# A change to a kernel

A Trainium2 kernel in raw Bass. Each change is traced through the code before it is run; then its result is given, and at the end why.

## The inputs

From the reference program:

~~~python
D_MODEL = 1024
BATCH = 1
SEQ = 512
DEPTH = 1
DEC_BATCH = 8
DEC_SEQ = 1
PAST_LEN = 2048
PAGE_SIZE = 128
N_META = 16
GLA_HEADS = 4
GLA_DK = 64
GLA_DV = 128
GLA_LOWRANK = 16
GLA_GATE_TAU = 16.0
GLA_CHUNK = 64
SWA_HEADS = 8
SWA_KV_HEADS = 2
SWA_HEAD_DIM = 64
SWA_GROUP = SWA_HEADS // SWA_KV_HEADS
WINDOW = 128
SWA_BLOCK = 128
NUM_BUCKETS = 32
MAX_DISTANCE = 128
N_EXPERTS = 32
TOP_K = 4
D_FF = 1024
SWIGLU_ALPHA = 1.702
SWIGLU_LIMIT = 7.0
MOE_BLOCK = 128
RMS_EPS = 1e-6
GLA_QK = GLA_HEADS * GLA_DK
GLA_V = GLA_HEADS * GLA_DV
SWA_Q = SWA_HEADS * SWA_HEAD_DIM
SWA_KV = SWA_KV_HEADS * SWA_HEAD_DIM
MIX_WIDTH = GLA_V + SWA_Q
IN_SIZES = (GLA_QK, GLA_QK, GLA_V, GLA_V, GLA_LOWRANK, SWA_Q, SWA_KV, SWA_KV)
D_IN = GLA_QK * 2 + GLA_V * 2 + GLA_LOWRANK + SWA_Q + SWA_KV * 2
kernel_name = "hymba_gla_swa_sink_moe_step"
_drawn_inputs = setup_inputs
def setup_inputs(seed: int = 0) -> dict:
    key = jax.random.key(seed)
    ks = iter(jax.random.split(key, 32))
    f32 = jnp.float32
    def nrm(shape, scale=1.0):
        return jax.random.normal(next(ks), shape, f32) * scale
    def gain(shape):
        return 1.0 + nrm(shape, 0.1)
    return {
        "x_prompt": nrm((BATCH, SEQ, D_MODEL)),
        "x_sample": nrm((DEC_BATCH, DEC_SEQ, D_MODEL)),
        "state_gla": nrm((DEPTH, DEC_BATCH, GLA_HEADS, GLA_DK, GLA_DV)),
        "cache_swa_k": nrm((DEPTH, DEC_BATCH, WINDOW, SWA_KV_HEADS, SWA_HEAD_DIM)),
        "cache_swa_v": nrm((DEPTH, DEC_BATCH, WINDOW, SWA_KV_HEADS, SWA_HEAD_DIM)),
        "meta_tokens": nrm((N_META, D_MODEL)),
        "rel_bias_table": nrm((NUM_BUCKETS, SWA_HEADS), 0.5),
        "g_mix": gain((DEPTH, D_MODEL)),
        "w_in": nrm((DEPTH, D_MODEL, D_IN), D_MODEL ** -0.5),
        "w_a_up": nrm((DEPTH, GLA_LOWRANK, GLA_QK), GLA_LOWRANK ** -0.5),
        "b_a": nrm((DEPTH, GLA_QK), 0.1),
        "g_gla_out": gain((DEPTH, GLA_DV)),
        "g_swa_out": gain((DEPTH, SWA_Q)),
        "attn_sinks": nrm((DEPTH, SWA_HEADS), 0.5),
        "w_out": nrm((DEPTH, MIX_WIDTH, D_MODEL), MIX_WIDTH ** -0.5),
        "g_ffn": gain((DEPTH, D_MODEL)),
        "w_router": nrm((DEPTH, D_MODEL, N_EXPERTS), D_MODEL ** -0.5),
        "b_router": nrm((DEPTH, N_EXPERTS), 0.01),
        "w_up": nrm((DEPTH, N_EXPERTS, D_MODEL, 2 * D_FF), D_MODEL ** -0.5),
        "b_up": nrm((DEPTH, N_EXPERTS, 2 * D_FF), 0.01),
        "w_down": nrm((DEPTH, N_EXPERTS, D_FF, D_MODEL), D_FF ** -0.5),
        "b_down": nrm((DEPTH, N_EXPERTS, D_MODEL), 0.01),
        "g_final": gain((D_MODEL,)),
    }
def setup_inputs(seed=0):
    import zlib
    import numpy as np
    out = dict(_drawn_inputs(seed))
    spreads = {}
    factors = {'attn_sinks': 8.0, 'b_up': 8.0, 'b_down': 8.0}
    for name, (base, spread) in spreads.items():
        noise = np.random.default_rng([zlib.crc32(name.encode()), seed]).standard_normal(out[name].shape)
        drawn = base * np.exp(spread * noise) if base else spread * noise
        out[name] = jnp.asarray(drawn.astype(out[name].dtype))
    for name, factor in factors.items():
        out[name] = (out[name] * factor).astype(out[name].dtype)
    return out
~~~

## The kernel

This version passes the check below. Parts that the changes do not touch are left out, as marked.

~~~python
import math
from contextlib import ExitStack
import concourse.bass as bass
from concourse import mybir
F32 = mybir.dt.float32
F32R = mybir.dt.float32r
BF16 = mybir.dt.bfloat16
I32 = mybir.dt.int32
U32 = mybir.dt.uint32
ALU = mybir.AluOpType
ACT = mybir.ActivationFunctionType
AX = mybir.AxisListType.X
P = 128
D = 1024
KT = D // P
SEQ, META, NS = 512, 16, 8
SMALL = META + NS
PT = SEQ // P
NTILE = PT + 1
T = SMALL + SEQ
HALF = T // 2
TOK = SEQ + NS
GH, DK, DV, LOWRANK, CHUNK = 4, 64, 128, 16, 64
QH, KVH, HD, WIN = 8, 2, 64, 128
NE, TOPK, FF = 32, 4, 1024
ALPHA, LIMIT, EPS, TAU = 1.702, 7.0, 1e-6, 16.0
# ... lines 27 to 36 left out
MAXBLK = NE + TOK * TOPK // SUB + 1
EARLY_TILES = PT
BLKS = MAXBLK + 3
# ... lines 40 to 42 left out
UNIT = 2048
COLS = D // 2 // 32
UPU, DNU = 8, 4
# ... lines 46 to 50 left out
NVEC = 2 * KT + 2
SLOT = [9, 11, 10, 5, 6, 0, 1, 2, 3, 4, 7, 8]
def moe_layer(nc, x_prompt, x_sample, state_gla, cache_k, cache_v, meta, bias_tab, g_mix, w_in, w_a_up, b_a,
# ... lines 54 to 62 left out
    with ExitStack() as ctx:
# ... lines 64 to 82 left out
        ident = keep("ident", [P, P])
# ... lines 84 to 102 left out
        R = Region(RAW0, SPL0)
        raw = R("raw", [P, UPB, UNIT])
        R = Region(SPL0, SPL0 + KT * T * 4)
# ... lines 106 to 114 left out
        R = Region(SPL0 + KT * T * 4, GV0)
# ... lines 116 to 132 left out
        R.at = max(R.at, ahead_at + AHEAD * UNIT * 4)
# ... lines 134 to 146 left out
        R = Region(RAW0, SPL0)
# ... lines 148 to 154 left out
        R = Region(SPL0, KEEP0)
# ... lines 156 to 166 left out
        B = Region(gla0 + 3 * 2 * T * 4, R.at)
# ... lines 168 to 175 left out
        B = Region(R.at, R.at + NTILE * KVH * HD * 4)
        own_pos_k = B("own_pos_k", [P, NTILE, TOPK, NE])
        lst = Region(R.at, B.at)("lst", [P, 3, BLKS])
        sv = R("sv", [P, NTILE, KVH * HD])
        B = Region(R.at, R.at + NS * 2 * DV * 4)
# ... lines 181 to 189 left out
        g_mixT, g_outT, b_aT = vecT[:, 0:KT], vecT[:, KT:2 * KT], vecT[:, 2 * KT:NVEC]
        b_col = R("b_col", [P, 1])
        sum_ident = R("sum_ident", [P, NE])
        vec_rows = R("vec_rows", [NVEC, P])
        stat = R("stat", [P, 16])
        sink_bc = R("sink_bc", [P, QH])
        sink_col = R("sink_col", [QH, 1])
        row_ok = R("row_ok", [SMALL, 1])
# ... lines 198 to 204 stand in the diff
        hot_sb = R("hot_sb", [BUCKETS, WIN])
        bias_s = R("bias_s", [QH, WIN])
        at_block.append(Region(chunk_at, R.at)("at_block3", [P, NTILE, BLKS]))
        norm = R("norm", [P, 48])
        soft = R("soft", [P, 4, QH])
# ... lines 210 to 214 left out
        B = Region(SPL0, SPL0 + KT * T * 4)
        a_gla = B("a_gla", [P, GH, P])
        B.at += UPU * SUB * 4
        blk_diag = B("blk_diag", [BLKS, 3, BLKS])
        lg_parts = B("lg_parts", [P, P])
        tables_at = B.at
        B = Region(gla0, gla0 + 3 * 2 * T * 4)
# ... lines 222 to 226 left out
        B = Region(RAW0, w_ab_end)
        w_out_sb = B("w_out_sb", [P, KT, D])
        xr = B("xr", [P, D])
        B = Region(w_c0, x_at)
        probs = B("probs", [P, QH, 2 * P])
        pT = B("pT", [P, 4, 4, P])
# ... lines 233 to 238 stand in the diff
        o_s = nc.alloc_sbuf_tensor_at("o_s", [QH, NS, P], F32, offset=base + x_at)
        sig_small = nc.alloc_sbuf_tensor_at("sig_small", [SMALL, GH * DV], F32, offset=base + x_at)
        B = Region(x_at + D * 4, SPL0)
# ... lines 242 to 251 left out
        mix_small = nc.alloc_sbuf_tensor_at("mix_small", [P, D], F32, offset=base + RAW0 + 11 * UNIT * 4)
        q_swa = B("q_swa", [P, NS, QH])
        var_small = B("var_small", [SMALL, D // 2])
        B = Region(tables_at, SPL0 + KT * T * 4)
# ... lines 256 to 274 left out
        ps = ctx.enter_context(nc.psum_tensor("ps", [P, 8, 512], F32))
        ld_x = [sem(f"ld_x{t}") for t in range(NTILE)]
        ld_win = [sem(f"ld_win_{c}") for c in "abcd"]
        ld_tables, ld_gmix, ld_small, ld_biases = sem("ld_tables"), sem("ld_gmix"), sem("ld_small"), sem("ld_biases")
        cols_made = sem("cols_made")
        ld_wout, ld_sample, ld_new_rows, ld_attn = sem("ld_wout"), sem("ld_sample"), sem("ld_new_rows"), sem("ld_attn")
# ... lines 281 to 294 left out
        ksT_psum, ksT_copied, s_score_psum, s_shifted, s_exp, s_probs = (
            sem("ksT_psum"), sem("ksT_copied"), sem("s_score_psum"), sem("s_shifted"), sem("s_exp"), sem("s_probs"))
        s_pT_psum, s_pT_copied, s_pv_psum, s_o_copied = sem("s_pT_psum"), sem("s_pT_copied"), sem("s_pv_psum"), sem("s_o_copied")
        score_psum, max_ready, exp_done, pT_psum, pT_copied, pv_psum, pv_copied = (
            sem("score_psum"), sem("max_ready"), sem("exp_done"), sem("pT_psum"), sem("pT_copied"), sem("pv_psum"), sem("pv_copied"))
        m_var, m_root, mix_ready, mixT_psum, mixT_ready, out_psum, small_made = (
            sem("m_var"), sem("m_root"), sem("mix_ready"), sem("mixT_psum"), sem("mixT_ready"), sem("out_psum"), sem("small_made"))
        x2_var, x2_root, h2_ready, h2_stored = sem("x2_var"), sem("x2_root"), sem("h2_ready"), sem("h2_stored")
        h2T_psum, h2T_ready, part_psum, part_copied, lg_psum, top_ready, gate_exp, routed = (
# ... lines 304 to 328 left out
        def bc(ap, axis, shape):
            return ap.unsqueeze(axis).to_broadcast(list(shape))
# ... lines 331 to 342 left out
        class Own:
            def __init__(self, eng, s, start=0):
                self.eng, self.s, self.start, self.n = eng, s, start, 0
            def step(self, ins):
                ins.then_inc(self.s, 1)
                self.n += 1
                return ins
            def settle(self):
                self.eng.wait_ge(self.s, self.start + self.n)
            def do(self, ins):
                self.step(ins)
                self.settle()
# ... lines 355 to 369 left out
        def expert(e, b):
            if isinstance(b, int) and b == 0:
                return 0
            at = slice(b, b + 1) if isinstance(b, int) else bass.ds(b, 1)
            return e.value_load(blk_row[0:1, at], min_val=0, max_val=NE - 1)
        def is_new(e, b):
            at = slice(BLKS + b, BLKS + b + 1) if isinstance(b, int) else bass.ds(b + BLKS, 1)
# ... lines 377 to 380 left out
        POS_BANK, ORDER_BANK, TABLE_AT = 4, 6, 2 * NE
# ... lines 382 to 389 left out
        def _(pool):
# ... lines 391 to 437 left out
            pool.memset(scan_keep[:, META:SMALL], 0.0).then_inc(scan_set, 1)
            pool.memset(scan_keep[:, SMALL:T:CHUNK], 0.0).then_inc(scan_set, 1)
            pool.wait_ge(rowp_psum, NROWP)
            made.do(pool.memset(zeros[:], 0.0))
            made.do(pool.memset(chosen[:, 0], 0.0))
# ... lines 443 to 449 stand in the diff
            pool.wait_ge(h2_stored, 16 * EARLY_TILES)
            pool.wait_ge(slots_cleared, CLEARED)
# ... lines 452 to 500 left out
        def _(sp):
            def load_up(e, j, cond):
                src = w_up[0, column(e)].rearrange("a (p c) n -> c p (a n)", c=UPU)[j]
                if cond is None:
                    sp.dma_start(raw[:, SLOT[j], :], src).then_inc(landed[j], 16)
                else:
                    sp.sem_inc(weights_asked, 1)
                    sp.dma_start(raw[:, SLOT[j], :], src, cond=cond).then_inc(landed[j], 16)
            def load_ahead(e, j, cond):
                src = w_up[0, column(e)].rearrange("a (p c) n -> c p (a n)", c=UPU)[j]
                sp.dma_start(ahead[:, j, :], src, cond=cond).then_inc(ahead_landed, 16)
            def load_down(e, j, cond):
                src = w_down[0, column(e)].rearrange("a (p c r) n -> c p (a r n)", c=DNU, r=2)[j]
                if cond is None:
                    sp.dma_start(raw[:, SLOT[UPU + j], :], src).then_inc(landed[UPU + j], 16)
                else:
                    sp.sem_inc(weights_asked, 1)
                    sp.dma_start(raw[:, SLOT[UPU + j], :], src, cond=cond).then_inc(landed[UPU + j], 16)
            for j in range(UPB):
                sp.sem_inc(landed[j], 16)
            sp.dma_start(x_sb[0:META, 0, :], meta).then_inc(ld_x[0], 16)
            sp.dma_start(x_sb[META:SMALL, 0, :], x_sample.rearrange("b s d -> (b s) d")).then_inc(ld_x[0], 16)
            for i in range(PT):
                sp.dma_start(x_sb[:, 1 + i, :], x_prompt[0, P * i:P * i + P, :]).then_inc(ld_x[1 + i], 16)
            for c, (dst, c0, c1) in enumerate(((w_a_cols, GA, SV), (w_b_cols, 0, GV), (w_c_cols, GV, GA), (w_d_cols, SV, DIN))):
                sp.dma_start(dst[:], w_in[0, :, c0:c1].rearrange("(k p) n -> p k n", p=P)).then_inc(ld_win[c], 16)
# ... lines 527 to 533 left out
            for src, dst in ((cache_k, k_s), (cache_v, v_s)):
                for j0, j1 in ((0, WIN - 16), (WIN - 16, WIN - 1)):
                    sp.dma_start(dst[j0:j1, :, :], src[0, :, j0 + 1:j1 + 1].rearrange("b j g d -> j b (g d)")).then_inc(ld_sample, 16)
            sp.wait_ge(colp_psum, NCOLP)
            sp.dma_start(xr[0:META, :], meta).then_inc(ld_xr, 16)
            sp.dma_start(xr[META:SMALL, :], x_sample.rearrange("b s d -> (b s) d")).then_inc(ld_xr, 16)
            sp.wait_ge(sv_copied, 1)
            sp.dma_start(v_s[WIN - 1:WIN, :, :], sv[META:SMALL, 0, :]).then_inc(ld_new_rows, 16)
            sp.wait_ge(rowsT_copied, 1)
# ... lines 543 to 549 stand in the diff
            sp.dma_start(cv_s[0].rearrange("b j g d -> j b (g d)"), v_s[:]).then_inc(caches_stored, 16)
            sp.wait_ge(s_state_made, NS)
            sp.dma_start(st_s[0].rearrange("b (r h) k v -> (h k) b r v", h=2), states[:]).then_inc(outputs, 16)
            sp.wait_ge(s_o_copied, 1)
# ... lines 554 to 560 stand in the diff
            sp.wait_ge(skew_written, 16)
            skewed = bass.AP(tensor=skew_dram.tensor, offset=P - 1, ap=[[QH * 3 * P - 1, P], [3 * P, QH], [1, 2 * P]])
            sp.dma_start(bias_sb[:], skewed).then_inc(skew_read, 16)
            sp.wait_ge(rowp_psum, NROWP)
            sp.dma_start(g_ffn_bc[:], g_ffn[0:1, :].to_broadcast([P, D])).then_inc(ld_attn, 16)
            sp.dma_start(w_router_sb[:], w_router[0].rearrange("(k p) n -> p k n", p=P)).then_inc(ld_attn, 16)
            sp.wait_ge(consts, NCONST + 1)
            sp.dma_start(xn_dram[SEQ - P:SEQ, :].rearrange("p (h x) -> p h x", h=4),
                         bc(zeros[:], 1, [P, 4, 2 * P])).then_inc(slots_cleared, 16)
            sp.wait_ge(sv_copied, NTILE)
            sp.dma_start(cv_p[0, 0].rearrange("j g d -> j (g d)"), sv[:, NTILE - 1, :]).then_inc(outputs, 16)
            sp.wait_ge(state_made, 9)
            sp.dma_start(st_p[0, 0].rearrange("(r h) k v -> (h k) r v", h=2), gla_state[:, 8]).then_inc(outputs, 16)
            for t in range(NTILE):
                n, lo = (NS, META) if t == 0 else (P, 0)
                first = SEQ if t == 0 else P * (t - 1)
                if t == PT:
                    sp.wait_ge(mixT_psum, 2)
# ... lines 579 to 581 left out
                    sp.wait_ge(max_ready, PT)
                    load_up(0, 2, None)
                    sp.wait_ge(pv_psum, PT)
# ... lines 585 to 591 stand in the diff
                        load_up(0, j, None)
                sp.wait_ge(h2_ready, t + 1)
                if t == PT:
# ... lines 595 to 641 left out
            def load_last_down(e, j):
                src = w_down[0, column(e)].rearrange("a (p c r) n -> c p (a r n)", c=DNU, r=2)[j]
                sp.wait_ge(up_used, UPU * sent + (UPU + j + 1))
                sp.dma_start(raw[:, LAST_DOWN[j], :], src).then_inc(last_down_landed[j], 16)
# ... lines 646 to 665 left out
            for i, t in enumerate(LAST_ORDER):
                n, first_row, token = parts[t]
                dst = y_s.rearrange("b s d -> (b s) d") if t == 0 else y_p[0, token:token + n, :]
                sp.wait_ge(t_y, i + 1)
                sp.dma_start(dst, t_x2[t][first_row:first_row + n, :]).then_inc(t_stored, 16)
            sp.wait_ge(t_stored, 16 * NTILE)
        @block.scalar
        def _(act):
            own = Own(act, act_own)
            with nc.allow_non_contiguous_dma(reason="columns of small tables"):
                act.dma_start(tab_sb[:], bias_tab).then_inc(ld_tables, 16)
# ... lines 677 to 683 stand in the diff
                act.wait_ge(x_var, t + 1)
                act.activation(stat[0:r, 5 + t:6 + t], stat[0:r, t:t + 1], ACT.Sqrt).then_inc(x_root, 1)
                act.wait_ge(x_rstd, t + 1)
                act.activation(x_sb[0:r, t, :], x_sb[0:r, t, :], ACT.Copy, scale=stat[0:r, 10 + t:11 + t]).then_inc(hn_ready, 1)
            act.wait_ge(skew_psum, 1)
            for i in range(2):
                own.step(act.activation(skew_src[:, 4 * i:4 * i + 4, P:2 * P], ps[:, i, :].rearrange("p (h x) -> p h x", h=4), ACT.Copy))
# ... lines 691 to 694 left out
            with nc.allow_non_contiguous_dma(reason="columns of small tables"):
# ... lines 696 to 699 left out
                act.dma_start(sink_bc[:], sinks[0:1, :].to_broadcast([P, QH])).then_inc(ld_small, 16)
# ... lines 701 to 703 left out
            def copy_colp(n):
                name = COLP[n // 2][0]
                half = slice(HALF * (n % 2), HALF * (n % 2) + HALF)
                src = ps[:, n % 4, 0:HALF]
# ... lines 708 to 715 left out
                dst, func, kw = {
# ... lines 717 to 722 left out
                act.activation(dst, src, func, **kw).then_inc(colp_copied, 1)
# ... lines 724 to 729 left out
            act.activation(z_l[:], z_l[:], ACT.Ln, bias=1.0).then_inc(soft_ready, 1)
# ... lines 731 to 733 left out
            act.activation(e_pos[:], decay[:], ACT.Exp, scale=1.0 / TAU).then_inc(exps_ready, 1)
            act.activation(kd[:], decay[:], ACT.Exp, scale=-1.0 / TAU).then_inc(exps_ready, 1)
            act.activation(ks[:], ks[:], ACT.Exp, scale=1.0 / TAU).then_inc(exps_ready, 1)
            def small_roots():
# ... lines 738 to 748 stand in the diff
            act.wait_ge(cols_made, 3)
            for i in range(2):
                half = slice(GH * DV // 2 * i, GH * DV // 2 * (i + 1))
                own.step(act.activation(gv[0:SMALL, 0, half], ps[QUAD[i], 4, 0:256], ACT.Copy))
                own.step(act.activation(gate[0:SMALL, 0, half], ps[QUAD[2 + i], 4, 0:256], ACT.Copy))
# ... lines 754 to 762 left out
            def take_gv(t):
                act.wait_ge(rowp_psum, 3 * t)
                act.activation(gv[:, t, :], ps[:, 4 if t > 1 else 6, :], ACT.Copy).then_inc(gv_copied, 1)
# ... lines 766 to 768 left out
            def take_sv(t):
                act.wait_ge(rowp_psum, 3 * t + 2)
                act.activation(sv[:, t, :], ps[:, 6, 0:P], ACT.Copy).then_inc(sv_copied, 1)
# ... lines 772 to 774 left out
            for hf in range(2):
                act.wait_ge(ksT_psum, hf + 1)
                act.activation(kT_s[:, 4 * hf:4 * hf + 4, :], ps[:, hf, :].rearrange("p (b j) -> p b j", b=4),
                               ACT.Copy).then_inc(ksT_copied, 1)
# ... lines 779 to 787 left out
            def softmax(t):
                act.wait_ge(max_ready, t)
                w0 = P - META if t == 1 else 0
# ... lines 791 to 794 left out
            def move_pT(t, quarters=range(4)):
                for q in quarters:
                    g, part = q // 2, q % 2
# ... lines 798 to 813 left out
            def take_h2T(t):
                r = rows[t]
                for hf in range(2):
                    act.wait_ge(h2T_psum, 2 * t + hf + 1)
                    act.activation(mixT[:, 4 * hf:4 * hf + 4, 0:r],
                                   ps[:, 4 + hf, :].rearrange("p (k q) -> p k q", k=4)[:, :, 0:r], ACT.Copy).then_inc(h2T_ready, 1)
            def take_parts(t):
# ... lines 821 to 823 left out
                act.activation(lg_parts[:, 0:r], ps[:, 7, 0:r], ACT.Identity, bias=b_col[:]).then_inc(part_copied, 1)
            def gate_powers(t):
                r = rows[t]
                act.wait_ge(top_ready, t + 1)
                act.activation(norm[0:r, 32:36], top_v[0:r, 0:TOPK], ACT.Exp, bias=norm[0:r, 40:41],
                               accum_out=norm[0:r, 41:42]).then_inc(gate_exp, 1)
            def seed_up(b, banks):
                act.wait_ge(up_staged, b + 1)
                act.activation(ps[:, banks[0], :], bias_up[:, 0, :], ACT.Copy)
                act.activation(ps[:, banks[1], :], bias_up[:, 1, :], ACT.Copy).then_inc(up_seeded, 1)
            def take_turned(b, dst):
                for n, a in enumerate(TURN_ORDER[b]):
                    act.wait_ge(x0_psum, 2 * b + n + 1)
                    for h in range(2):
                        act.activation(dst[SUB * h:SUB * h + SUB, 4 * a:4 * a + 4], turned(b, a, h), ACT.Copy).then_inc(xT_ready, 4)
            for t in range(NTILE):
# ... lines 840 to 852 left out
                    move_pT(t + 1, (0,))
                x2_rms(t)
# ... lines 855 to 867 stand in the diff
                act.wait_ge(down_staged, b + 1)
                act.wait_ge(y_ready, b + 1)
                act.activation(ps[:, 2, :], bias_dn[:], ACT.Copy).then_inc(down_seeded, 1)
            def hold(b):
                act.wait_ge(gathered, 16 * b + 16)
                act.wait_ge(xT_ready, 16 * b)
                act.activation(x_hold[:], x_rows[:], ACT.Copy).then_inc(x_held, 1)
            def sigmoid(b):
                act.wait_ge(g_ready, b + 1)
                act.activation(act_s[:], act_g[:], ACT.Sigmoid, scale=ALPHA).then_inc(sigm_ready, 1)
            def y_out(b):
                act.wait_ge(dn_used, DNU * b + 3 * DNU)
                act.wait_ge(y_free, b + 1)
                act.activation(y_rows[:], ps[:, 2, :], ACT.Copy).then_inc(y_ready, 1)
# ... lines 882 to 941 left out
        def _(dve):
            own = Own(dve, dve_own)
            step, settle, do = own.step, own.settle, own.do
# ... lines 945 to 1034 left out
            def take_states(p):
                dve.wait_ge(kv_psum, p + 1)
                for c in ((0,) if p == 0 else (2 * p - 1, 2 * p)):
                    src = ps[:, state_bank(c), 0:256].rearrange("p (r v) -> p r v", r=2)
# ... lines 1039 to 1049 left out
            for b in range(NS):
                dve.wait_ge(outer_psum, b // 2 + 1)
                for r in range(2):
                    src = ps[:, b // 2, 256 * (b % 2) + P * r:256 * (b % 2) + P * r + P]
# ... lines 1054 to 1071 left out
            dve.tensor_tensor(p_s[:], p_s[:], bc(small_s[:, 3, :], 2, [QH, NS, WIN]), ALU.mult).then_inc(s_probs, 1)
            take_states(1)
            def mask_gla(t):
                dve.wait_ge(a_psum, t)
                for i in range(2):
                    dve.tensor_tensor(a_gla[:, i:GH:2, :], ps[:, 2 + i, 0:256].rearrange("p (h q) -> p h q", h=2),
                                      bc(same_chunk[:], 1, [P, 2, P]), ALU.mult).then_inc(a_masked, 1)
            def take_gla(t):
                r = rows[t]
                bank = 2 if t else 0
                dst = mix if t else mix_small
                dve.wait_ge(o_psum, t + 1)
                if t:
                    dve.wait_ge(mixT_psum, 2 * t)
# ... lines 1086 to 1088 left out
            def scores(t):
                w0 = P - META if t == 1 else 0
# ... lines 1091 to 1095 left out
                for i in range(4):
                    step(dve.tensor_tensor(probs[:, 2 * i:2 * i + 2, w0:2 * P],
                                           ps[:, i, :].rearrange("p (h j) -> p h j", h=2)[:, :, w0:2 * P],
                                           bias_sb[:, 2 * i:2 * i + 2, w0:2 * P], ALU.add))
                settle()
                do(dve.tensor_reduce(soft[:, 0, :], probs[:, :, w0:2 * P], AX, ALU.max))
                do(dve.tensor_tensor(soft[:, 0, :], soft[:, 0, :], sink_bc[:], ALU.max))
                step(dve.tensor_scalar(soft[:, 1, :], soft[:, 0, :], -1.0, None, ALU.mult))
# ... lines 1104 to 1121 stand in the diff
                src = mix if t else mix_small
                dve.wait_ge(o_copied, 2 * t + 2)
                do(dve.tensor_tensor(scratch, src[0:r, 0:D // 2], src[0:r, 0:D // 2], ALU.mult))
                do(dve.tensor_reduce(norm[0:r, 0:4], scratch.rearrange("p (h v) -> p h v", h=GH), AX, ALU.add))
                if t:
                    do(dve.tensor_scalar(norm[:, 0:4], norm[:, 0:4], 1.0 / DV, EPS, ALU.mult, ALU.add))
                    dve.sem_inc(m_var, 1)
            def small_variances():
                src = mix_small[0:SMALL, D // 2:D]
                do(dve.tensor_tensor_reduce(var_small[:], src, src, 1.0, 0.0, ALU.mult, ALU.add, norm[0:SMALL, 4:5]))
                step(dve.tensor_scalar(norm[0:SMALL, 0:4], norm[0:SMALL, 0:4], 1.0 / DV, EPS, ALU.mult, ALU.add))
# ... lines 1133 to 1144 stand in the diff
                for h in range(GH):
                    m = mix[:, DV * h:DV * h + DV]
                    step(dve.scalar_tensor_tensor(m, m, norm[:, 16 + h:17 + h], gate[:, t, DV * h:DV * h + DV], ALU.mult, ALU.mult))
                settle()
# ... lines 1149 to 1157 stand in the diff
                for h in range(GH):
                    m = mix_small[0:SMALL, DV * h:DV * h + DV]
                    step(dve.scalar_tensor_tensor(m, m, norm[0:SMALL, 16 + h:17 + h], gate[0:SMALL, 0, DV * h:DV * h + DV],
                                                  ALU.mult, ALU.mult))
                m = mix_small[0:SMALL, D // 2:D]
                step(dve.tensor_scalar(m, m, norm[0:SMALL, 20:21], None, ALU.mult))
                settle()
                dve.sem_inc(mix_ready, 1)
            def take_mixT(t, halves):
                r = rows[t]
                for hf in halves:
                    dve.wait_ge(mixT_psum, 2 * t + hf + 1)
                    if t:
                        dve.wait_ge(part_psum, t)
                    dve.tensor_tensor(mixT[:, 4 * hf:4 * hf + 4, 0:r],
                                      ps[:, 4 + hf, :].rearrange("p (k q) -> p k q", k=4)[:, :, 0:r],
                                      bc(g_outT[:, 4 * hf:4 * hf + 4], 2, [P, 4, r]), ALU.mult).then_inc(mixT_ready, 1)
            def residual(t):
# ... lines 1176 to 1188 left out
                dve.sem_inc(x2_var, 1)
# ... lines 1190 to 1204 left out
            def route_experts(t):
                r = rows[t]
                of = chosen[0:r, t]
# ... lines 1208 to 1261 left out
            dve.tensor_copy(pT_s[:], ps[:, 2, 0:NS * QH].rearrange("p (b h) -> p b h", b=NS)).then_inc(s_pT_copied, 1)
            do(dve.memset(mix_small[0:SMALL, D // 2:D], 0.0))
            dve.wait_ge(s_pv_psum, 1)
            dve.tensor_copy(o_s[:], ps[0:QH, 2:4, :].rearrange("p a (b x) -> p (a b) x", b=4)).then_inc(s_o_copied, 1)
            take_states(2)
            take_gates(3)
            dve.wait_ge(o_moved, 16 * QH)
            small_variances()
            make_small_mix()
            take_states(3)
# ... lines 1272 to 1311 stand in the diff
            choose(PT)
            route_experts(PT)
# ... lines 1314 to 1515 left out
            step, do, settle = own.step, own.do, own.settle
# ... lines 1517 to 1566 left out
        def _(pe):
            mm = nc.tensor.matmul
            pe.wait_ge(ld_tables, 32)
            for h in range(QH):
                mm(ps[:, h // 4, P * (h % 4):P * (h % 4) + P], tab_sb[:, h:h + 1].to_broadcast([BUCKETS, P]), hot_sb[:],
# ... lines 1572 to 1578 stand in the diff
                pe.wait_ge(hn_ready, t + 1)
                for hf in range(2):
                    n = 2 * t + hf
# ... lines 1582 to 1589 left out
            def column_product(n):
# ... lines 1591 to 1598 left out
                if name == "ga":
                    for k in range(KT):
                        part = slice(32 * (k % 4), 32 * (k % 4) + 32)
# ... lines 1602 to 1639 left out
            def state_products(p):
# ... lines 1641 to 1644 left out
                for c in ((0,) if p == 0 else (2 * p - 1, 2 * p)):
                    t, r0, n = (0, 0, META) if c == 0 else (p, CHUNK * ((c - 1) % 2), CHUNK)
                    for h in range(GH):
                        part, pair = head(h)
# ... lines 1649 to 1669 left out
            for b in range(NS):
                for h in range(GH):
                    part, pair = head(h)
                    at = 256 * (b % 2) + DV * pair
# ... lines 1674 to 1692 left out
            for h in range(GH):
                part, pair = head(h)
# ... lines 1695 to 1699 left out
            pe.wait_ge(s_probs, 1)
# ... lines 1701 to 1717 left out
            def score(t):
                if t == 1:
# ... lines 1720 to 1726 stand in the diff
                    g = h // 4
                    half = slice(HD * g, HD * g + HD)
                    q = sqT[half, h % 4, a:z]
                    dst = ps[:, h // 2, 256 * (h % 2):256 * (h % 2) + 256]
                    if t == 1:
                        mm(dst[:, P - META:P], q, skT[half, 0:META], start=True, stop=True)
# ... lines 1733 to 1736 left out
            def gla_weights(t):
                pe.wait_ge(max_ready, t)
                a, z = cols[t]
                for h in range(GH):
                    part, pair = head(h)
# ... lines 1742 to 1746 left out
            def gla(t):
# ... lines 1748 to 1753 left out
                for pair in range(2):
# ... lines 1755 to 1757 left out
                    for odd, c in ((0, 0), (1, 1), (0, 1), (1, 0)):
                        part = slice(DK * odd, DK * odd + DK)
# ... lines 1760 to 1763 left out
            def attend(t):
                def turn(g):
                    for part in range(2):
                        q = 4 * (t - 1) + 2 * g + part
                        c0, n = (P - META, META) if t == 1 and part == 0 else (P * part, P)
                        if g:
                            pe.wait_ge(pT_copied, q - 1)
# ... lines 1771 to 1792 stand in the diff
                    pe.wait_ge(mix_ready, 1)
                    pe.wait_ge(gv_copied, NTILE)
                    pe.wait_ge(gate_made, NTILE)
                    pe.wait_ge(state_made, 9)
                    for hf in range(2):
                        for k in range(4):
# ... lines 1799 to 1805 stand in the diff
                        for i in range(4):
                            ins = mm(ps[32 * i:32 * i + SMALL, 6, 0:256], mixT[:, k, 0:r], w_out_sb[:, k, 256 * i:256 * i + 256],
                                     start=(k == 0), stop=(k == KT - 1))
# ... lines 1809 to 1816 stand in the diff
                        gla_weights(t + 1)
                    pe.wait_ge(mixT_ready, 2 * t + k // 4 + 1)
                    for n in range(2):
                        if k == 0 and n == 1:
                            pe.wait_ge(top_ready, t)
# ... lines 1822 to 1837 stand in the diff
                out(1, 0)
                pe.wait_ge(top_ready, PT)
                out(0, 1)
                early_positions()
                out(1, 1)
                out(2, 0)
# ... lines 1844 to 1850 stand in the diff
                mark_written(FIRST_BANKS)
                out(4, 1)
# ... lines 1853 to 1866 left out
            def router(t):
                r = rows[t]
                for k in range(KT):
                    pe.wait_ge(h2T_ready, 2 * t + k // 4 + 1)
# ... lines 1871 to 1877 left out
            def early_positions():
                pe.wait_ge(routed, EARLY_TILES)
                for t in range(EARLY_TILES + 1):
                    dst = ps[:, 0, t:t + 1]
# ... lines 1882 to 1927 left out
            for t in range(PT):
                mix_out(t)
                gla(t + 1)
                attend(t + 1)
                turn_h2(t)
# ... lines 1933 to 1939 stand in the diff
            first_up(1)
            first_half(2, 0)
# ... lines 1942 to 1957 left out
            for t in range(NTILE + 1):
                dst = ps[:, POS_BANK, NE * t:NE * t + NE]
# ... lines 1960 to 1971 left out
            pe.wait_ge(order_made, 1)
            mm(ps[:, ORDER_BANK, 0:NE], ones_f[0:NE, :], blocks_ahead[:], start=True, stop=True).then_inc(order_psum, 1)
# ... lines 1974 to 1980 stand in the diff
                pe.wait_ge(xT_ready, 16 * b + 16)
                for j in range(UPU):
# ... lines 1983 to 2119 left out
~~~

## The check

Each version is built for the chip and then run in the instruction-level simulator with its race detector on. The run must end, and the outputs must be finite and agree with the reference within bounds. A version can fail by a data race, a semaphore race, a deadlock, NaN or inf, wrong values, a read of memory that it has not written, or a refusal by the build. The simulator fills memory that was never written with NaN and refuses most reads of bytes that still belong to an earlier tile.

## Change 1, to the kernel above

~~~diff
--- before.py
+++ after.py
@@ -198,7 +198,7 @@
         pidx = R("pidx", [P, 1])
         before = R("before", [P, P], BF16)
         ones_b = R("ones_b", [P, P], BF16)
-        ones_f = R("ones_f", [BLKS, P])
+        ones_f = R("ones_f", [P, P])
         chunk_at = R.at
         same_chunk = R("same_chunk", [P, P])
         tab_sb = R("tab_sb", [BUCKETS, QH])
@@ -233,6 +233,8 @@
         mix = B("mix", [P, D])
         mixT = B("mixT", [P, KT, P])
         h2 = B("h2", [P, D])
+        oT, rstd, eps_col = mix[:, D // 2:D].rearrange("p (h q) -> p h q", h=4), mix[:, 0:P], norm[:, 44:45]
+        oT_sq = pT[:, 3]
         g_ffn_bc = B("g_ffn_bc", [P, D])
         w_router_sb = B("w_router_sb", [P, KT, NE])
         p_s = nc.alloc_sbuf_tensor_at("p_s", [QH, NS, WIN], F32, offset=base + x_at)
@@ -443,7 +445,7 @@
             made.do(pool.memset(pT[:, 0], 0.0))
             made.do(pool.memset(pT[:, 2], 0.0))
             pool.drain().then_inc(mixer_left, 1)
-            pool.wait_ge(mix_ready, 2 * PT + 1)
+            pool.wait_ge(mix_ready, PT + 1)
             pool.wait_ge(o_psum, NTILE)
             own.do(pool.memset(x_rows[:], 0.0))
             pool.sem_inc(y_free, 1)
@@ -543,7 +545,11 @@
             sp.dma_start(k_s[WIN - 1:WIN, :, :], sk_rows_s[META:SMALL, :]).then_inc(ld_new_rows, 16)
             sp.dma_start(ck_p[0, 0].rearrange("j g d -> j (g d)"), ck_rows[:]).then_inc(outputs, 16)
             sp.wait_ge(outer_psum, NS // 2)
-            sp.dma_start(w_out_sb[:], w_out[0].rearrange("(k p) n -> p k n", p=P)).then_inc(ld_wout, 16)
+            sp.dma_start(w_out_sb[:, 0:GH, :], w_out[0][0:D // 2].rearrange("(k p) n -> p k n", p=P)).then_inc(ld_wout, 16)
+            for g in range(KVH):
+                of = slice(D // 2 + 4 * HD * g, D // 2 + 4 * HD * g + 4 * HD)
+                sp.dma_start(w_out_sb[HD * g:HD * g + HD, GH:KT, :],
+                             w_out[0][of].rearrange("(h x) n -> x h n", x=HD)).then_inc(ld_wout, 16)
             sp.wait_ge(ld_sample, LOADED_SAMPLE)
             sp.wait_ge(ld_new_rows, 32)
             sp.dma_start(ck_s[0].rearrange("b j g d -> j b (g d)"), k_s[:]).then_inc(caches_stored, 16)
@@ -554,7 +560,8 @@
             for g in range(KVH):
                 for hh in range(4):
                     h = 4 * g + hh
-                    sp.dma_start(mix_small[META:SMALL, D // 2 + HD * h:D // 2 + HD * h + HD],
+                    at = D // 2 + P * hh + HD * g
+                    sp.dma_start(mix_small[META:SMALL, at:at + HD],
                                  o_s[h:h + 1, :, HD * g:HD * g + HD]).then_inc(o_moved, 16)
             sp.wait_ge(s_pv_psum, 1)
             sp.wait_ge(caches_stored, 32)
@@ -585,7 +592,7 @@
                     load_up(0, 3, None)
                     for j in range(AHEAD):
                         load_ahead(1, j, None)
-                    sp.wait_ge(mixT_psum, 2 * NTILE)
+                    sp.wait_ge(mixT_ready, 2 * NTILE)
                     load_up(0, 4, None)
                     sp.wait_ge(out_psum, NTILE)
                     for j in range(5, UPU):
@@ -677,7 +684,9 @@
                 act.dma_start(hot_sb[:], bucket_hot).then_inc(ld_tables, 16)
                 act.dma_start(vec_rows[0:KT, :], g_mix[0].rearrange("(k p) -> k p", p=P)).then_inc(ld_gmix, 16)
                 act.dma_start(vec_rows[KT:KT + GH, :], g_gla[0:1, :].to_broadcast([GH, P])).then_inc(ld_gmix, 16)
-                act.dma_start(vec_rows[KT + GH:2 * KT, :], g_swa[0].rearrange("(k p) -> k p", p=P)).then_inc(ld_gmix, 16)
+                for g in range(KVH):
+                    act.dma_start(vec_rows[KT + GH:2 * KT, HD * g:HD * g + HD],
+                                  g_swa[0][4 * HD * g:4 * HD * g + 4 * HD].rearrange("(h x) -> h x", x=HD)).then_inc(ld_gmix, 16)
                 act.dma_start(vec_rows[2 * KT:NVEC, :], b_a[0].rearrange("(k p) -> k p", p=P)).then_inc(ld_gmix, 16)
             for t in range(NTILE):
                 r = rows[t]
@@ -738,11 +747,17 @@
                 act.wait_ge(m_var, 1)
                 act.activation(norm[0:SMALL, 8:13], norm[0:SMALL, 0:5], ACT.Sqrt).then_inc(m_root, 1)
             def gla_roots(t):
-                act.wait_ge(m_var, 2 * t)
+                act.wait_ge(m_var, t + 1)
                 act.activation(norm[:, 8:12], norm[:, 0:4], ACT.Sqrt).then_inc(m_root, 1)
             def swa_root(t):
-                act.wait_ge(m_var, 2 * t + 1)
-                act.activation(norm[:, 12:13], norm[:, 4:5], ACT.Sqrt).then_inc(m_root, 1)
+                act.wait_ge(mixT_psum, 2 * t + 2)
+                act.activation(rstd, ps[:, 5, 0:P], ACT.Sqrt, scale=1.0 / (QH * HD), bias=eps_col).then_inc(m_root, 1)
+            def take_attention(t):
+                act.wait_ge(pv_psum, t)
+                act.activation(oT_sq, ps[:, 6, :].rearrange("p (h q) -> p h q", h=4), ACT.Square)
+                for i in range(4):
+                    ins = act.activation(oT[:, i, :], ps[:, 6, P * i:P * i + P], ACT.Copy, scale=g_outT[:, GH + i:GH + i + 1])
+                ins.then_inc(pv_copied, 1)
             def roots_ahead():
                 act.activation(norm[0:1, 47:48], ident[0:1, 0:1], ACT.Sqrt)
             act.wait_ge(rowp_psum, 2)
@@ -855,13 +870,12 @@
                 if 0 < t < PT:
                     move_pT(t + 1, (1, 2, 3))
                 if t < PT:
+                    take_attention(t + 1)
                     gla_roots(t + 1)
-                if t < PT - 1:
-                    swa_root(t + 1)
                 take_h2T(t)
                 take_parts(t)
-                if t == PT - 1:
-                    swa_root(PT)
+                if t < PT:
+                    swa_root(t + 1)
                 gate_powers(t)
             act.drain().then_inc(mixer_left, 1)
             def seed_down(b):
@@ -1104,18 +1118,14 @@
                 step(dve.tensor_tensor(soft[:, 3, :], sink_bc[:], soft[:, 0, :], ALU.subtract))
                 settle()
                 dve.sem_inc(max_ready, 1)
-            def take_attention(t):
+            def scale_probs(t):
+                w0 = P - META if t == 1 else 0
                 dve.wait_ge(exp_done, (QH + 1) * t)
                 do(dve.tensor_tensor(soft[:, 0, :], soft[:, 2, :], soft[:, 3, :], ALU.add))
                 do(dve.reciprocal(soft[:, 0, :], soft[:, 0, :]))
-                dve.wait_ge(pv_psum, t)
                 for g in range(KVH):
-                    step(dve.tensor_tensor(
-                        mix[:, D // 2 + 256 * g:D // 2 + 256 * g + 256].rearrange("p (h x) -> p h x", h=4),
-                        ps[:, g, :].rearrange("p (h x) -> p h x", h=4)[:, :, HD * g:HD * g + HD],
-                        bc(soft[:, 0, 4 * g:4 * g + 4], 2, [P, 4, HD]), ALU.mult))
-                settle()
-                dve.sem_inc(pv_copied, 1)
+                    of = probs[:, 4 * g:4 * g + 4, w0:2 * P]
+                    dve.tensor_tensor(of, of, bc(soft[:, 0, 4 * g:4 * g + 4], 2, [P, 4, 2 * P - w0]), ALU.mult).then_inc(s_probs, 1)
             def gla_variance(t):
                 r = rows[t]
                 scratch = a_gla[0:r].rearrange("p h q -> p (h q)") if t else var_small[:]
@@ -1133,12 +1143,6 @@
                 step(dve.tensor_scalar(norm[0:SMALL, 4:5], norm[0:SMALL, 4:5], 1.0 / (QH * HD), EPS, ALU.mult, ALU.add))
                 settle()
                 dve.sem_inc(m_var, 1)
-            def swa_variance():
-                src = mix[:, D // 2:D]
-                do(dve.tensor_tensor_reduce(a_gla[:].rearrange("p h q -> p (h q)"), src, src, 1.0, 0.0, ALU.mult, ALU.add,
-                                            norm[:, 4:5]))
-                do(dve.tensor_scalar(norm[:, 4:5], norm[:, 4:5], 1.0 / (QH * HD), EPS, ALU.mult, ALU.add))
-                dve.sem_inc(m_var, 1)
             def make_gla_mix(t):
                 dve.wait_ge(m_root, 2 * t)
                 do(dve.reciprocal(norm[:, 16:20], norm[:, 8:12]))
@@ -1149,9 +1153,8 @@
                 dve.sem_inc(mix_ready, 1)
             def make_swa_mix(t):
                 dve.wait_ge(m_root, 2 * t + 1)
-                do(dve.reciprocal(norm[:, 20:21], norm[:, 12:13]))
-                do(dve.tensor_scalar(mix[:, D // 2:D], mix[:, D // 2:D], norm[:, 20:21], None, ALU.mult))
-                dve.sem_inc(mix_ready, 1)
+                do(dve.reciprocal(rstd, rstd))
+                dve.tensor_tensor(mixT[:, GH:KT, :], oT, bc(rstd, 1, [P, 4, P]), ALU.mult).then_inc(mixT_ready, 1)
             def make_small_mix():
                 dve.wait_ge(m_root, 1)
                 do(dve.reciprocal(norm[0:SMALL, 16:21], norm[0:SMALL, 8:13]))
@@ -1272,40 +1275,37 @@
             take_gates(4)
             take_states(4)
             step(dve.tensor_reduce(sum_ident[:], ident[:].rearrange("p (i e) -> p e i", e=NE), AX, ALU.add))
+            step(dve.memset(eps_col, EPS))
             take_mixT(0, (0, 1))
             scores(1)
             mask_gla(1)
             take_gla(1)
             gla_variance(1)
+            scale_probs(1)
             for t in range(PT - 1):
                 residual(t)
                 if t:
                     take_gla(t + 1)
                     gla_variance(t + 1)
-                take_attention(t + 1)
-                swa_variance()
                 make_gla_mix(t + 1)
-                make_swa_mix(t + 1)
                 take_mixT(t + 1, (0,))
                 choose(t)
-                take_mixT(t + 1, (1,))
+                make_swa_mix(t + 1)
                 scores(t + 2)
                 route_experts(t)
                 route_gates(t)
                 mask_gla(t + 2)
+                scale_probs(t + 2)
             residual(PT - 1)
             take_gla(PT)
             gla_variance(PT)
             make_gla_mix(PT)
-            take_attention(PT)
             take_mixT(PT, (0,))
             choose(PT - 1)
             route_experts(PT - 1)
             early_list()
-            swa_variance()
+            make_swa_mix(PT)
             indices(0)
-            make_swa_mix(PT)
-            take_mixT(PT, (1,))
             route_gates(PT - 1)
             stage_first()
             residual(PT)
@@ -1572,7 +1572,7 @@
                    start=True, stop=True)
             mm(ps[0:QH, 2, 0:WIN], tab_sb[:], hot_sb[:], start=True, stop=True).then_inc(skew_psum, 1)
             pe.wait_ge(consts, 1)
-            pe.wait_ge(ld_gmix, 64)
+            pe.wait_ge(ld_gmix, 5 * 16)
             pe.transpose(ps[:, 3, 0:NVEC], vec_rows[:], ident[0:NVEC, 0:NVEC]).then_inc(vec_psum, 1)
             for t in range(NTILE):
                 r = rows[t]
@@ -1720,7 +1720,6 @@
                     pe.wait_ge(s_o_copied, 1)
                     pe.wait_ge(o_copied, 2)
                 else:
-                    pe.wait_ge(pv_copied, t - 1)
                     pe.wait_ge(o_copied, 2 * t)
                 a, z = cols[t]
                 for h in (0, 4, 1, 5, 2, 6, 3, 7):
@@ -1771,22 +1770,27 @@
                         for i in range(4):
                             ins = pe.transpose(ps[0:n, 4 + part, P * i:P * i + P], probs[:, 4 * g + i, c0:c0 + n], ident[:])
                         ins.then_inc(pT_psum, 1)
-                def weigh(g):
-                    pe.wait_ge(pT_copied, 4 * (t - 1) + 2 * g + 2)
-                    for i in range(4):
-                        dst = ps[:, g, P * i:P * i + P]
-                        mm(dst, pT[:, 2 * g, i, :], sv[:, t - 1, :], start=True, stop=False)
-                        ins = mm(dst, pT[:, 2 * g + 1, i, :], sv[:, t, :], start=False, stop=True)
-                    return ins
-                pe.wait_ge(exp_done, (QH + 1) * t)
+                pe.wait_ge(s_probs, 2 * t)
                 turn(0)
                 if t == 1:
                     unread(1)
+                pe.wait_ge(s_probs, 2 * t + 1)
                 turn(1)
                 if t == 1:
                     unread(1)
-                weigh(0)
-                weigh(1).then_inc(pv_psum, 1)
+                pe.wait_ge(pT_copied, 4 * t)
+                pe.wait_ge(x2_var, t)
+                for part in range(2):
+                    for g in range(KVH):
+                        ins = mm(ps[HD * g:HD * g + HD, 6, :], sv[:, t - 1 + part, HD * g:HD * g + HD],
+                                 pT[:, 2 * g + part].rearrange("p h q -> p (h q)"), start=(part == 0), stop=(part == 1))
+                ins.then_inc(pv_psum, 1)
+            def sum_squares(t):
+                pe.wait_ge(pv_copied, t)
+                pe.wait_ge(h2T_ready, 2 * t)
+                for i in range(4):
+                    ins = mm(ps[:, 5, 0:P], ones_f[:], oT_sq[:, i, :], start=(i == 0), stop=(i == 3))
+                ins.then_inc(mixT_psum, 1)
             def mix_out(t):
                 r = rows[t]
                 if t == 0:
@@ -1799,7 +1803,7 @@
                             ins = pe.transpose(ps[:, 4 + hf, P * k:P * k + r], mix_small[0:r, P * (4 * hf + k):P * (4 * hf + k + 1)],
                                                ident[0:r, 0:r])
                         ins.then_inc(mixT_psum, 1)
-                    pe.wait_ge(ld_wout, 16)
+                    pe.wait_ge(ld_wout, 3 * 16)
                     pe.wait_ge(sv_copied, NTILE)
                     for k in range(KT):
                         pe.wait_ge(mixT_ready, k // 4 + 1)
@@ -1809,8 +1813,8 @@
                     ins.then_inc(out_psum, 1)
                     gla_weights(1)
                     return
-                turn_mix(t, 0)
-                turn_mix(t, 1)
+                turn_mix(t)
+                sum_squares(t)
                 sum_parts(t - 1)
                 for k in range(KT):
                     if k == 5:
@@ -1822,16 +1826,17 @@
                         ins = mm(ps[0:r, 6 + n, :], mixT[:, k, 0:r], w_out_sb[:, k, 512 * n:512 * n + 512], start=(k == 0),
                                  stop=(k == KT - 1))
                 ins.then_inc(out_psum, 1)
-            def turn_mix(t, hf):
-                pe.wait_ge(mix_ready, 2 * t + hf)
-                pe.wait_ge(h2T_ready, 2 * t - 1 + hf)
+            def turn_mix(t):
+                pe.wait_ge(mix_ready, t + 1)
+                pe.wait_ge(h2T_ready, 2 * t - 1)
                 for k in range(4):
-                    ins = pe.transpose(ps[:, 4 + hf, P * k:P * k + P], mix[:, P * (4 * hf + k):P * (4 * hf + k + 1)], ident[:])
+                    ins = pe.transpose(ps[:, 4, P * k:P * k + P], mix[:, P * k:P * k + P], ident[:])
                 ins.then_inc(mixT_psum, 1)
             def last_mix_out():
                 def out(k, n):
                     return mm(ps[:, 6 + n, :], mixT[:, k, :], w_out_sb[:, k, 512 * n:512 * n + 512], start=(k == 0),
                               stop=(k == KT - 1))
+                sum_squares(PT)
                 sum_parts(PT - 1)
                 pe.wait_ge(mixT_ready, 2 * PT + 1)
                 out(0, 0)
@@ -1844,7 +1849,6 @@
                 find(0, EARLY_TILES)
                 out(2, 1)
                 out(3, 0)
-                turn_mix(PT, 1)
                 out(3, 1)
                 pe.wait_ge(mixT_ready, 2 * PT + 2)
                 out(4, 0)
@@ -1933,7 +1937,7 @@
                 if t + 2 < NTILE:
                     score(t + 2)
                 if t == PT - 1:
-                    turn_mix(PT, 0)
+                    turn_mix(PT)
                 router(t)
             last_mix_out()
             first_up(0)
@@ -1974,7 +1978,7 @@
             first_up(7)
             def table():
                 pe.wait_ge(over_made, 1)
-                mm(ps[:, ORDER_BANK, TABLE_AT:TABLE_AT + 3 * BLKS], ones_f[:], blk_diag[:].rearrange("p a b -> p (a b)"), start=True,
+                mm(ps[:, ORDER_BANK, TABLE_AT:TABLE_AT + 3 * BLKS], ones_f[0:BLKS, :], blk_diag[:].rearrange("p a b -> p (a b)"), start=True,
                    stop=True).then_inc(over_psum, 1)
             def up(b):
                 pe.wait_ge(up_seeded, b + 1)
~~~

### Trace

1. The hunks in order.
 - `ones_f` goes from [BLKS, P] to [P, P].
 - New views: `oT` = mix[:, 512:1024], `rstd` = mix[:, 0:128], `eps_col` = norm[:, 44:45], `oT_sq` = pT[:, 3].
 - Pool waits `mix_ready` PT+1 = 5, not 9.
 - `w_out_sb` loads in three DMAs, and the rows of k 4..7 are permuted.
 - `o_s` goes to permuted columns of `mix_small`.
 - SP's slot for load_up(0, 4) waits `mixT_ready` 10.
 - `g_swa` loads in two DMAs.
 - ACT: new counts for `m_var`, `swa_root` reads bank 5, `take_attention` reads bank 6.
 - DVE: `scale_probs` on `s_probs`; `swa_variance` is gone; `make_swa_mix` writes mixT; `eps_col` memset; new order.
 - PE: `ld_gmix` 80, no `pv_copied` wait in score, attention into bank 6, `sum_squares` into bank 5, `turn_mix` on one half, `table` with ones_f[0:BLKS].

2. Layout of the permuted dimension. The product `ps[HD * g:HD * g + HD, 6, :]` puts value x of head 4g+i at partition 64g+x, column block i. The weights put w_out[512+256g+64h+x] at partition 64g+x, k = 4+h. The gain puts g_swa[256g+64h+x] in row 12+h, column 64g+x, which transposes to the same place. The small tile writes head 4g+hh at 512+128hh+64g, so its transpose k = 4+hh has it at partition 64g+x. All four agree. The small variance is a sum over all 512 values, so the permutation leaves it alone.

3. Arithmetic. `scale_probs` divides by soft2+soft3 before the product, so bank 6 holds normalised attention. Square, then `ones_f[:]` over 128 partitions and four blocks, sums 512 squares into every partition; Sqrt with scale 1/512 and EPS, then a reciprocal, is the old rule. The gain is applied in the Copy and `rstd` in `make_swa_mix`. Shapes are [P, 4, P] throughout. The result is the same formula.

4. Counts. `m_var`: 1 small, then one per tile, so `gla_roots(t)` needs t+1. `m_root`: 1, then gla and swa in ACT order, 2t and 2t+1; DVE waits exactly these. `mixT_psum`: 2 for tile 0, then turn_mix 2t+1 and sum_squares 2t+2; `swa_root(1)` waits 4. `s_probs`: 1 from the small tile, then t=1 gives 2 and 3, t=4 gives 8 and 9; PE waits 2t and 2t+1. `mix_ready` for t=4 is 5. `mixT_ready` ends at 10. `ld_gmix` has five DMAs, 80; `ld_wout` three, 48. Every figure matches.

5. Bank 6. attend(t) waits `x2_var` t, which residual(t-1) signals, and for t above 1 that is the reader of banks 6 and 7. The next writer is mix_out(t), behind `sum_squares`, which waits `pv_copied` t; ACT is strict FIFO by the Trainium skill's PSUM page, so the Square is done as well. The two g groups are interleaved with start flags, but they write partitions 0-63 and 64-127. The same page says zero regions are per bank and quadrant, so neither start clears the other.

6. Banks 4 and 5. `sum_squares(t)` waits `h2T_ready` 2t, so both h2T halves of tile t-1 have left. ACT's reading of bank 5 precedes `m_root` 2t+1, then `mixT_ready` 2t+2, which PE awaits before k=4 and so before attend(t+1) writes bank 5. `turn_mix(t)` needs only bank 4, and 2t-1 covers it. For the last tile, `find` runs between sum_squares and out(4, 0); its bank is in left-out lines, so no finding is taken there.

7. Banks 0 and 1 after the removed `pv_copied` wait. Attention no longer writes them. score(t+2) waits `o_copied` 2t+4, which follows scores(t+1) on DVE. Closed.

8. The reused half of mix. `rstd` lands on mix[:, 0:128] after `mixT_psum` 2t+2, so turn_mix(t) has read it. take_gla(t+1) overwrites it only later on DVE than make_swa_mix(t), behind the settles of scores(t+1), which cover that read. `oT` for tile t is written after pv_psum t, hence after x2_var t, hence after out_psum t, for which PE had awaited `mixT_ready` of tile t-1. Both reuses are ordered.

9. `oT_sq` is a live pT quarter (g=1, part=1). It is written after `pv_psum` t, when all weighing has read pT. The next move_pT of quarter 3 waits for transposes that PE issues after sum_squares(t), and matmuls complete in program order (TensorE page of the Trainium skill). That reuse is safe.

10. Does load_up(0, 3), released at pv_psum PT, hit pT[:, 3]? In bytes from RAW0: w_a is 656·8·4 = 20992, w_b 16384, so w_c0 is about 37376 if they follow each other. probs ends at 45568; pT[:, 3] is 51712..53760; mix is 53760..57856. SLOT[3] = 5 is 40960..49152, clear of it. SLOT[4] = 6 is 49152..57344, covering pT[:, 3], rstd and most of oT, and its wait became `mixT_ready` 10, after the last reader. The changed wait fits this map exactly.

11. mixT. make_swa_mix lacks a `part_psum` wait, yet take_mixT(t, (0,)) earlier on DVE waits `part_psum` t, so the router has read h2T out of mixT.

12. The pool's earlier x_rows memset. The removed wait guarded `swa_variance`, which used a_gla as scratch. The last a_gla users are now gla(PT), under `o_psum`, and gla_variance(PT), before make_gla_mix(PT) raises `mix_ready` to 5. The address of x_rows is not printed; a_gla as the shared buffer fits the old waits.

13. Deadlock. ACT at t: take_attention(t+1) needs pv, which needs residual(t) and pT copies already issued by ACT. swa_root(t+1) sits after take_h2T(t) and take_parts(t), and PE's sum_squares(t+1) needs only those, pv_copied and mix_ready t+2. DVE's choose(t) needs sum_parts(t), after sum_squares. scale_probs(t+2) needs softmax(t+2), which ACT can reach after gate_powers(t), fed by choose(t). At the end swa_root(PT) precedes gate_powers(PT-1), and indices(0) follows make_swa_mix(PT); `find` waits on neither in a ring. No cycle shows.

14. New names' first writers. `eps_col` is memset under `own`, settled before mix_ready 2, which leads to mixT_psum 4. Whether other columns near 44 collide is in left-out lines. `ones_f`'s memset is left out; a full-tile write now covers 128 partitions, at the same bytes per partition. probs rewritten by scores(t+1) follows score_psum, behind PE's transposes.

15. Forecast: no fault shows. The riskiest new access is ACT's write to pT[:, 3] after pv_psum, closed by `sp.wait_ge(mixT_ready, 2 * NTILE)` before slot 6. What remains is the left-out lines, among them x_rows, find's bank, the columns near 44 and the ones_f memset. A pass is expected.

Verdict before the run: it passes the check (chance of passing: 77 in 100).

### Result

The version passed the check. It also gave the right result on a Trainium2 chip.

## Why change 1 passed

A near version deadlocked:

~~~text
DeadlockException: Deadlock detected!
simulate(): machine quiescent with 30 timeline(s) still parked — deadlock:
  core 0 I-1530: parked on SemWait { wait: SyncWait { sync_type: semaphore, id: 229, ant_name: Some("x0_psum"), wait_mode: sem_ge_imm, wait_value: Some(1), wait_reg: None }, receive_overhead_ns: 4 }
  core 0 I-2320: parked on SemWait { wait: SyncWait { sync_type: semaphore, id: 183, ant_name: Some("out_psum"), wait_mode: sem_ge_imm, wait_value: Some(5), wait_reg: None }, receive_overhead_ns: 7 }
[cut]
~~~

From that version to this one:

~~~diff
--- before.py
+++ after.py
@@ -446,5 +446,5 @@
             made.do(pool.memset(pT[:, 2], 0.0))
             pool.drain().then_inc(mixer_left, 1)
-            pool.wait_ge(mix_ready, 2 * PT + 1)
+            pool.wait_ge(mix_ready, PT + 1)
             pool.wait_ge(o_psum, NTILE)
             own.do(pool.memset(x_rows[:], 0.0))
~~~

The easiest place to break is the tally of `mix_ready`. The code decides it: a wait is met only if the increments issued can reach its value.

Here `make_small_mix` gives one, and `make_gla_mix` gives one for each t from 1 to 4. The new `make_swa_mix` ends in `.then_inc(mixT_ready, 1)`, and its old `dve.sem_inc(mix_ready, 1)` is gone. The total is 5, where the old code reached 1 + 2·4 = 9. Pool's `pool.wait_ge(mix_ready, PT + 1)` asks for exactly 5, and PE's largest wait in `turn_mix(PT)` is also 5.

The near version differs only in that Pool line, which still asked for `2 * PT + 1` = 9. Pool stops there for ever, so `own.do(pool.memset(x_rows[:], 0.0))`, `pool.sem_inc(y_free, 1)` and everything behind them on that queue never run. The message does not name Pool's wait among the lines shown. It shows `x0_psum` parked at 1, likely because no rows reach the turning step, and `out_psum` parked at 5, the last projection. How the stall reaches `out_psum` lies in left-out lines. In the passing kernel before the change, 9 was right because `make_swa_mix` raised the semaphore too.

The trace in hindsight. The forecast was right. Step 4 decided it with "`mix_ready` for t=4 is 5", and step 12 tied that 5 to Pool's line. Neither asked what a value left at 9 would do, and step 13 looked for rings only among ACT, DVE and PE.

Step 12 is false in "The removed wait": the wait remains, as `pool.wait_ge(mix_ready, PT + 1)`, lowered from 9 to 5.

Step 10's base addresses, the x_rows address in step 12, find's bank in step 6, and in step 14 the columns near 44 and the `ones_f` memset rested on left-out lines or a guess. The pass shows none of them broke the simulated run.

To carry over. When a change drops an increment from a semaphore, total the remaining increments and compare every wait on it, including those on engines whose own work did not change.
